# A change to a kernel

A Trainium2 kernel in raw Bass for eight cores. Each change is traced through the code before it is run; then its result is given, and at the end why.

## The inputs

From the reference program:

~~~python
D_MODEL = 1024
BATCH = 1
SEQ = 16384
DEPTH = 1
N_MEM = 256
D_MIX = D_MODEL
D_A = D_MIX // 2
D_B = D_MIX - D_A
CONV_A_W = 3
CONV_B_W = 31
D_IN_ALL = 3 * D_A + 2 * D_B
XA_HEADS = 4
XA_HEAD_DIM = D_MODEL // XA_HEADS
D_FF = int(math.ceil((8 * D_MODEL / 3) / 256) * 256)
RMS_EPS = 1e-6
LN_EPS = 1e-5
kernel_name = "hybrid_parallel_conv_groups_xattn_swiglu"
def setup_inputs(seed: int = 0) -> dict:
    key = jax.random.key(seed)
    ks = jax.random.split(key, 24)
    f32 = jnp.float32
    def w(k, shape, fan_in):
        return jax.random.normal(k, shape, f32) * (fan_in ** -0.5)
    def gain(k, n):
        return jnp.ones((n,), f32) + 0.05 * jax.random.normal(k, (n,), f32)
    return {
        "x": jax.random.normal(ks[0], (BATCH, SEQ, D_MODEL), f32),
        "mem": jax.random.normal(ks[1], (BATCH, N_MEM, D_MODEL), f32),
        "mix_pre_g": gain(ks[2], D_MODEL),
        "w_mix_in": w(ks[3], (D_MODEL, D_IN_ALL), D_MODEL),
        "conv_a_w": w(ks[4], (CONV_A_W, D_A), CONV_A_W),
        "conv_b_w": w(ks[5], (CONV_B_W, D_B), CONV_B_W),
        "conv_b_b": 0.02 * jax.random.normal(ks[6], (D_B,), f32),
        "ln_b_g": gain(ks[7], D_B),
        "ln_b_b": 0.02 * jax.random.normal(ks[8], (D_B,), f32),
        "w_mix_out": w(ks[9], (D_MIX, D_MODEL), D_MIX),
        "mix_post_g": gain(ks[10], D_MODEL),
        "xa_pre_g": gain(ks[11], D_MODEL),
        "mem_norm_g": gain(ks[12], D_MODEL),
        "w_q": w(ks[13], (D_MODEL, XA_HEADS * XA_HEAD_DIM), D_MODEL),
        "w_k": w(ks[14], (D_MODEL, XA_HEADS * XA_HEAD_DIM), D_MODEL),
        "w_v": w(ks[15], (D_MODEL, XA_HEADS * XA_HEAD_DIM), D_MODEL),
        "w_o": w(ks[16], (XA_HEADS * XA_HEAD_DIM, D_MODEL), XA_HEADS * XA_HEAD_DIM),
        "xa_post_g": gain(ks[17], D_MODEL),
        "ffn_pre_g": gain(ks[18], D_MODEL),
        "w_gate": w(ks[19], (D_MODEL, D_FF), D_MODEL),
        "w_up": w(ks[20], (D_MODEL, D_FF), D_MODEL),
        "w_down": w(ks[21], (D_FF, D_MODEL), D_FF),
        "ffn_post_g": gain(ks[22], D_MODEL),
    }
~~~

## The kernel

This version passes the check below. Parts that the changes do not touch are left out, as marked.

~~~python
from contextlib import ExitStack
import numpy as np
import concourse.bass as bass
import concourse.mybir as mybir
from concourse.bass_utils import run_bass_kernel_spmd
F32 = mybir.dt.float32
BF16 = mybir.dt.bfloat16
ALU = mybir.AluOpType
AF = mybir.ActivationFunctionType
AX = mybir.AxisListType
NCORES = 8
D = 1024
SEQ = 16384
TPC = SEQ // NCORES
NB = TPC // 128
FT = 512
NF = TPC // FT
HALO = 32
# ... lines 19 to 21 left out
P = 16
TAU = TPC // P
HT = HALO // P
TW = HT + TAU
COLS = P * TW
NQ = 5
QW = COLS // NQ
GC = 128 // P
NG = 512 // GC
# ... lines 31 to 34 left out
SM_LNG = 12
SM_LNB = 16
SM_G2 = 20
# ... lines 38 to 40 left out
SM_N = 52
SB_BASE = 17408
SB_END = 229344
class Waits:
# ... lines 45 to 47 left out
    def wait_ge(self, sem, v):
        if self.passed.get(sem.name, 0) < v:
            self.e.wait_ge(sem, v)
            self.passed[sem.name] = v
def build_program():
    nc = bass.Bass("TRN2", target_bir_lowering=False)
    dr = lambda name, shape, kind="ExternalInput", dt=F32: nc.dram_tensor(name, shape, dt, kind=kind).ap()
# ... lines 55 to 60 left out
    gain_d = dr("gains", [4, 128, D])
# ... lines 62 to 70 left out
    wo_d = dr("w_o", [128, 8, D])
# ... lines 72 to 76 left out
    GN_MIXPOST, GN_XAPOST, GN_FFPRE, GN_FFPOST = range(4)
    MUL, ADD, POW = ALU.mult, ALU.add, ALU.pow
    with ExitStack() as stack:
        def buf(name, shape, dt, off):
            nbytes = int(np.prod(shape[1:])) * (4 if dt == F32 else 2)
            assert SB_BASE + off + nbytes <= SB_END, (name, off)
            return nc.alloc_sbuf_tensor_at(name, list(shape), dt, offset=SB_BASE + off)
# ... lines 84 to 86 left out
        lns = buf("lns", [128, 160], F32, 41472)
        winc = buf("winc", [128, 4, 8, 256], BF16, 45056)
        ya = buf("ya", [128, NB, 4, 128], BF16, 45056)
        wsb = buf("wsb", [128, NG * ND * P], BF16, 204800)
        xTs = [buf("xTs%d" % i, [128, 8, QW], F32, o) for i, o in enumerate((61440, 77824, 91136))]
        zst = buf("zst", [128, NG, P, GC], BF16, 61440)
        yb = buf("yb", [128, NB, 4, 128], BF16, 61440)
        wconv = buf("wconv", [128, NG * ND, 128], BF16, 77824)
        sqs = buf("sq", [128, 8 * QW], F32, 104448)
# ... lines 96 to 105 stand in the diff
        hmT = buf("hmT", [128, 8, NMEM], BF16, 193824)
        ones = buf("ones", [128, 128], F32, 197920)
        zph = buf("zph", [128, NG, HT], BF16, 198432)
        mkb = buf("mkb", [128, GC], BF16, 198688)
        hh = buf("hh", [128, 8, HT, P], BF16, 198720)
# ... lines 111 to 119 stand in the diff
        xs = buf("xs", [128, 4, D], F32, 126976)
        h2T = buf("h2T", [128, 8, 128], BF16, 147456)
        pT = buf("pT", [128, 8, 128], BF16, 149504)
        pb = buf("pb", [128, 2, D], BF16, 151552)
        G3 = buf("G3", [128, D], F32, 155648)
# ... lines 125 to 139 left out
        sm = buf("sm", [128, SM_N], F32, o)
# ... lines 141 to 147 left out
        pp = [stack.enter_context(nc.psum_tensor("pp%d" % i, [128, 1024], F32)) for i in range(4)]
# ... lines 149 to 152 left out
        def sem(name):
            return stack.enter_context(nc.semaphore(name))
        l_xT = [[sem("l_xT%d_%d" % (i, k)) for k in range(5)] for i in range(3)]
        l_wc = [sem("l_wc%d" % c) for c in range(4)]
        l_wg = [sem("l_wg%d" % k) for k in range(4)]
        l_wb = sem("l_wb")
        l_wk, l_wv, l_wq, l_wo, l_wout = sem("l_wk"), sem("l_wv"), sem("l_wq"), sem("l_wo"), sem("l_wout")
        l_gu = [sem("l_gu%d" % j) for j in range(NJ)]
        l_wd = [sem("l_wd%d" % j) for j in range(NJ // 2)]
        l_x = [sem("l_x%d" % s) for s in range(8)]
        s_x = [sem("s_x%d" % s) for s in range(8)]
        l_sm, l_id, l_cb, l_wsm, l_zT, s_zh = (sem(n) for n in ("l_sm", "l_id", "l_cb", "l_wsm", "l_zT", "s_zh"))
        l_g1, l_g2, l_g3, l_g4 = sem("l_g1"), sem("l_g2"), sem("l_g3"), sem("l_g4")
        p_r, p_cv, p_glu, p_h, p_kv, p_b, p_zt, p_conv, p_nt = (sem(n) for n in (
            "p_r", "p_cv", "p_glu", "p_h", "p_kv", "p_b", "p_zt", "p_conv", "p_nt"))
        p_A, p_B, p_out, p_ta, p_sc, p_tp, p_t3, p_gu = (sem(n) for n in (
            "p_A", "p_B", "p_out", "p_ta", "p_sc", "p_tp", "p_t3", "p_gu"))
        a_sq, a_lg, a_r, a_cv, a_glu, a_kv, a_cat, a_zt, a_yb, a_am, a_bm = (sem(n) for n in (
            "a_sq", "a_lg", "a_r", "a_cv", "a_glu", "a_kv", "a_cat", "a_zt", "a_yb", "a_am", "a_bm"))
        a_sqp, a_sqa, a_sq3, a_exp, a_ta, a_t3, a_sg = (sem(n) for n in (
            "a_sqp", "a_sqa", "a_sq3", "a_exp", "a_ta", "a_t3", "a_sg"))
# ... lines 174 to 184 stand in the diff
        CVO += [(q, c) for q in range(2, NQ) for c in range(4)]
# ... lines 186 to 193 stand in the diff
        def ev_slot(n):
            return EVI[n] % 3
        def ev_used(n):
# ... lines 197 to 203 stand in the diff
            if 0 <= s - 3 < NB:
                OUTO.append(NB + s - 3)
            if 0 <= s - 4 < NB:
# ... lines 207 to 216 left out
                DXO.append(s)
            if 0 <= s - 2 < NB:
# ... lines 219 to 226 stand in the diff
        DXO += list(range(2 * NB, 3 * NB))
        for t in range(NF):
# ... lines 229 to 231 left out
        TO += [("f", B) for B in range(4, NB)]
        OUTI, RI, DXI = order(OUTO), order(RS), order(DXO)
        TBANK = {n: i % 2 for i, n in enumerate(TO)}
        PO = [("c",) + u for u in CVO]
        for n in GS:
            if n[0] == "kv":
                PO += [("kv", n[1], 0), ("kv", n[1], 1)]
            elif n[0] == "b":
# ... lines 240 to 250 stand in the diff
                PO.append(("gu", 0, 3))
            if 0 <= s - 3 < NB:
                PO.append(("p", NB + s - 3))
        for t in range(NF):
            PO += [("gu", t, j) for j in range(4 if t == 0 else 0, NJ)] + [("p", 2 * NB + 4 * t + b) for b in range(4)]
        PAIR = {n: 1 + i % 3 for i, n in enumerate(PO)}
        assert len(PAIR) == len(PO)
# ... lines 258 to 263 left out
        HS.update({("f", B): B % 2 for B in range(4, NB)})
        last, HS_BEFORE = {}, {}
        for n in HSO + [("f", B) for B in range(4, NB)]:
# ... lines 267 to 297 left out
            i = (RI[n] - 1) % NST
            return st[:, i, 0:1], st[:, i, 2:3]
# ... lines 300 to 306 stand in the diff
            return [(0, 2), (2, 4), (4, 6), (6, 7), (7, 8)] if t < 3 else [(0, 2), (2, 4), (4, 6), (6, 8)]
        def squares(t, k):
# ... lines 309 to 321 left out
        def pe_program(e):
# ... lines 323 to 344 left out
            def t8(src, n, freed):
                h = tbank(n, freed)
                q.wait_ge(d_c, C_IDENT)
# ... lines 348 to 350 left out
            def R(t):
                h = tbank(("R", t), (a_lg, t + 1))
                q.wait_ge(d_c, C_ONES)
                q.wait_ge(*summed(t, len(pieces(t))))
                mm(pp[0][:, h * 512:h * 512 + qn(t)], ones[:], acc[:, t % 2, 0:qn(t)], 0, 1).then_inc(p_r, 1)
            def cv_unit(t, c):
# ... lines 357 to 360 left out
                for n, kc in [(n, kc) for kc in range(8) for n in range(2)]:
                    q.wait_ge(d_h, 8 * t + kc + 1)
# ... lines 363 to 368 left out
            def glu(b):
# ... lines 370 to 374 left out
                if b is None:
                    q.wait_ge(d_c, C_HH)
                for n in range(2):
# ... lines 378 to 381 left out
                    i.then_inc(p_glu, 1)
                held[p] = ((a_glu, GI[n0]), (d_z, GI[n0]))
            def halo_z():
                p = pair(("hzp",))
                q.wait_ge(l_zT, 16 * HT)
                q.wait_ge(d_c, C_IDENT)
# ... lines 388 to 393 left out
            def kv(v):
                q.wait_ge(l_wv if v else l_wk, 16)
                q.wait_ge(d_h, 8 * NQ + 8)
                for h in range(2):
                    p = pair(("kv", v, h))
                    for e4 in range(4):
# ... lines 400 to 402 left out
                        for kc in range(8):
                            i = mm(pp[p][:, e4 * 256:(e4 + 1) * 256], wkv[:, kc, ec * 128:(ec + 1) * 128], hmT[:, kc, :], kc, 8)
                        i.then_inc(p_kv, 1)
                    held[p] = ((a_kv, 2 * v + h + 1), (a_kv, 2 * v + h + 1))
            def b_unit(c):
                q.wait_ge(l_wb, 16)
                for h in range(2):
                    p = pair(("b", c, h))
                    for n in range(2):
                        free(p, n)
                        s = 8 * h + 4 * n
                        for kc in range(8):
                            i = mm(pp[p][:, n * 512:(n + 1) * 512].rearrange("p (s t) -> p s t", t=TAU), winb[:, c, kc, :],
# ... lines 416 to 421 stand in the diff
                   (a_zt, k + 1)).then_inc(p_zt, 1)
# ... lines 423 to 429 stand in the diff
                        free(p, gg // 4)
                        q.wait_ge(d_wc, g // 4 + 1)
                    for d in range(ND):
                        i = mm(pp[p][:, gg * 128:(gg + 1) * 128], zp[:, g, HT - d:HT - d + TAU],
                               wconv[:, g * ND + d, :], d, ND)
                i.then_inc(p_conv, 1)
                held[p] = ((d_conv, k + 1), (d_conv, k + 1))
# ... lines 437 to 443 stand in the diff
                p = pair(("p", b))
                q.wait_ge(l_wout, 16)
                for n in range(2):
                    free(p, n)
                    for kc in range(8):
                        if kc < 4:
                            q.wait_ge(d_ya, 2 * kc + b // 8 + 1)
                            y = ya[:, b, kc, :]
                        else:
                            q.wait_ge(a_yb, 4 * (b // 4) + kc - 3)
                            y = yb[:, b, kc - 4, :]
                        i = mm(pp[p][:, n * 512:(n + 1) * 512], y, w_out[:, kc, n * 512:(n + 1) * 512], kc, 8)
                i.then_inc(p_out, 1)
                held[p] = ((d_t, DXI[b]), (d_t, DXI[b]))
            def a_mm(dc):
                p = pair(("A", dc))
                q.wait_ge(l_wq, 16)
                q.wait_ge(a_kv, 2)
# ... lines 462 to 467 left out
                i.then_inc(p_A, 1)
                fr = am_done(dc)
                held[p] = (fr, fr)
            def b_mm(rc):
                p = pair(("B", rc))
                q.wait_ge(l_wo, 16)
                q.wait_ge(a_kv, 4)
                for n in range(2):
                    free(p, n)
                    for e2 in range(2):
                        ec = 2 * (rc // 2) + e2
                        i = mm(pp[p][:, n * 512:(n + 1) * 512], VT[:, ec, (rc % 2) * 128:(rc % 2 + 1) * 128],
                               wo[:, ec, n * 512:(n + 1) * 512], e2, 2)
                i.then_inc(p_B, 1)
                fr = (d_bm, rc // 2 + 1) if rc % 2 else (a_bm, rc // 2 + 1)
                held[p] = (fr, fr)
# ... lines 484 to 486 left out
            def t3(B):
                q.wait_ge(d_h3, B + 1)
                t8(lambda kc: hst[HS[("f", B)]][:, kc * 128:(kc + 1) * 128], ("f", B), (a_t3, B + 1)).then_inc(p_t3, 1)
# ... lines 490 to 497 stand in the diff
                        m = mm(pp[p][:, n * 512:(n + 1) * 512], h2T[:, kc, :], Am[:, kc, n * 512:(n + 1) * 512], kc, 8)
                m.then_inc(p_sc, 1)
# ... lines 500 to 503 left out
            def attn(i):
                p = pair(("p", NB + i))
                q.wait_ge(d_pT, i + 1)
                q.wait_ge(a_bm, 4)
                q.wait_ge(d_bm, 4)
                for n in range(2):
                    free(p, n)
                    for kc in range(8):
                        m = mm(pp[p][:, n * 512:(n + 1) * 512], pT[:, kc, :], Bm[:, kc, n * 512:(n + 1) * 512], kc, 8)
# ... lines 513 to 525 left out
            def down(t, b):
                n0 = 2 * NB + 4 * t + b
                p = pair(("p", n0))
                for j in range(NJ):
                    q.wait_ge(d_a, NJ * t + j + 1)
                    q.wait_ge(l_wd[j // 2], 16)
                    for n in range(2):
                        if j == 0:
                            free(p, n)
                        m = mm(pp[p][:, n * 512:(n + 1) * 512], actb[:, acslot(j), b * 128:(b + 1) * 128],
# ... lines 536 to 543 left out
            for n in GS:
                if n[0] == "g":
                    glu(n[1])
                elif n[0] == "hz":
                    glu(None)
                elif n[0] == "hzp":
                    halo_z()
                elif n[0] == "kv":
# ... lines 552 to 586 stand in the diff
                    scores(s - 2)
                if s == 18:
# ... lines 589 to 598 left out
        def act_program(e):
            q = Waits(e)
            squared = [(a_sq, 0)]
            def junk_free(sem, v):
                q.wait_ge(*squared[0])
                squared[0] = (sem, v)
            def square(t, part=None):
                n = qn(t)
                for k, (k0, k1) in enumerate(pieces(t)):
# ... lines 608 to 610 left out
                    if t:
                        q.wait_ge(*summed(t - 1, takes(t - 1, k1 - 1 if t < NQ else 7)))
                    e.activation(out=sqs[:, k0 * n:k1 * n].rearrange("p (k n) -> p k n", n=n), in_=xTs[t % 3][:, k0:k1, 0:n],
                                 func=AF.Square).then_inc(a_sq, 1)
            def rstd_cols(t):
                n = qn(t)
                q.wait_ge(p_r, t + 1)
                q.wait_ge(d_c, C_EPS)
                if t >= 2:
                    q.wait_ge(d_h, 8 * (t - 1))
                e.activation(out=Rb[:, t % 2, 0:n], in_=pp[0][:, (t % 2) * 512:(t % 2) * 512 + n], func=AF.Ln,
                             bias=epsc[:, 1:2]).then_inc(a_lg, 1)
                q.wait_ge(a_lg, t + 1)
                e.activation(out=Rb[:, t % 2, 0:n], in_=Rb[:, t % 2, 0:n], func=AF.Exp, scale=-0.5).then_inc(a_r, 1)
# ... lines 625 to 627 left out
            def cv_ev(t, c):
# ... lines 629 to 631 left out
                e.activation(out=ev[:, ev_slot(n), 0:QW], in_=pp[PAIR[n]][:, 0:QW], func=AF.Copy).then_inc(a_cv, 1)
            def glu_ev(n):
                m = 128 if n[0] == "g" else HALO
                ev_free(n)
                q.wait_ge(p_glu, 2 * GI[n] - 1)
                e.activation(out=ev[0:m, ev_slot(n), :], in_=pp[PAIR[n]][0:m, 0:512], func=AF.Tanh, scale=0.5).then_inc(a_glu, 1)
            def kv_out(v):
                for h in range(2):
                    q.wait_ge(p_kv, 8 * v + 4 * h + 4)
                    q.wait_ge(d_wc, 16 if v else 0)
                    e.activation(out=(VT if v else KT)[:, h * 4:(h + 1) * 4, :], in_=pp[PAIR[("kv", v, h)]][:, :].rearrange(
                        "p (a n) -> p a n", a=4), func=AF.Copy).then_inc(a_kv, 1)
            def tap(c):
                q.wait_ge(o_cv, c + 1)
                if c:
                    q.wait_ge(d_ya, 2 * c)
# ... lines 648 to 655 stand in the diff
                                     "p (r t) -> p r t", t=TAU), func=AF.Silu,
                                 scale=sm[:, SM_LNG + c:SM_LNG + c + 1],
                                 bias=sm[:, SM_LNB + c:SM_LNB + c + 1]).then_inc(a_yb, 1)
            def post_sq(n):
# ... lines 660 to 663 left out
                e.activation(out=sgb[:, :] if n >= 2 * NB else junk[:, :], in_=pp[PAIR[("p", n)]][:, :], func=AF.Square,
                             scale=1.0 / 32.0, accum_out=rst(("p", n))[0]).then_inc(a_sqp, 1)
            def sqa(i):
                q.wait_ge(d_x, DXI[i])
                junk_free(a_sqa, i + 1)
                e.activation(out=junk[:, :], in_=xtile(("r", i)), func=AF.Square, scale=1.0 / 32.0,
                             accum_out=rst(("a", i))[0]).then_inc(a_sqa, 1)
            def sq3(B):
                if B < 4:
                    q.wait_ge(d_x, DXI[NB + B])
                    junk_free(a_sq3, B + 1)
                    e.activation(out=junk[:, :], in_=xtile(("r", B)), func=AF.Square, scale=1.0 / 32.0,
                                 accum_out=rst(("f", B))[0]).then_inc(a_sq3, 1)
                    return
                q.wait_ge(*loaded(("f", B)))
                q.wait_ge(*hs_read(HS_BEFORE[("f", B)]))
                e.activation(out=hst[HS[("f", B)]], in_=xtile(("f", B)), func=AF.Square, scale=1.0 / 32.0,
                             accum_out=rst(("f", B))[0]).then_inc(a_sq3, 1)
            def tac(i):
# ... lines 683 to 685 left out
                e.activation(out=h2T[:, :, :], in_=tbv(TBANK[("a", i)]).rearrange("p (k n) -> p k n", n=128),
                             func=AF.Copy).then_inc(a_ta, 1)
            def t3c(B):
                q.wait_ge(p_t3, B + 1)
# ... lines 690 to 693 left out
                e.activation(out=h3[t % 2][:, :, b * 128:(b + 1) * 128], in_=tbv(TBANK[("f", B)]).rearrange(
                    "p (k n) -> p k n", n=128), func=AF.Copy).then_inc(a_t3, 1)
            def softmax_exp(i):
# ... lines 697 to 700 left out
                for hd in range(4):
                    e.activation(out=pb[:, i % 2, hd * 256:(hd + 1) * 256], in_=pp[PAIR[("s", i)]][:, hd * 256:(hd + 1) * 256],
                                 func=AF.Exp, bias=mx[:, m, hd:hd + 1], accum_out=mx[:, m, 4 + hd:5 + hd]).then_inc(a_exp, 1)
            def silu_gu(t, j):
# ... lines 705 to 710 left out
                e.activation(out=sg[:, j % 2, :], in_=pp[PAIR[("gu", t, j)]][:, 0:512], func=AF.Silu).then_inc(a_sg, 1)
# ... lines 712 to 728 left out
            for t in range(2, NQ):
# ... lines 730 to 733 left out
                if t + 2 <= NQ:
                    square(t + 2, (0, 1))
                cv_ev(t, 3)
                if t + 2 <= NQ:
# ... lines 738 to 740 left out
            for n in GS:
                if n[0] in ("g", "hz"):
# ... lines 743 to 754 stand in the diff
            def am(dc):
# ... lines 756 to 767 stand in the diff
                if 0 <= s - 2 < NB:
                    tac(s - 2)
                if 0 <= s - 5 < 4:
                    t3c(s - 5)
                if s < NB:
# ... lines 773 to 788 stand in the diff
                    silu_gu(0, 3)
            for t in range(NF):
# ... lines 791 to 799 left out
        def dve_program(e):
# ... lines 801 to 821 left out
            def h_cols(t, k0, k1):
# ... lines 823 to 825 left out
                for kc in range(k0, k1):
                    g = (SM_GX if t < NQ else SM_GM) + kc
                    out = hT[:, kc, t * QW:(t + 1) * QW] if t < NQ else hmT[:, kc, :]
                    stt(out, xTs[t % 3][:, kc, 0:n], sm[:, g:g + 1], Rb[:, t % 2, 0:n], MUL, MUL).then_inc(d_h, 1)
            def cv_mul(t, c):
# ... lines 831 to 834 left out
                tt(cvx[:, c, o:o + QW], pp[PAIR[n]][:, 512:512 + QW], ev[:, ev_slot(n), 0:QW], MUL).then_inc(d_cv, 1)
            def glu_z(n):
                q.wait_ge(a_glu, GI[n])
                q.wait_ge(p_glu, 2 * GI[n])
                if n[0] == "g":
                    stt(zst[:, :, n[1], :], ev[:, ev_slot(n), :].rearrange("p (g c) -> p g c", c=GC), 1.0,
                        pp[PAIR[n]][:, 512:1024].rearrange("p (g c) -> p g c", c=GC), ADD, MUL).then_inc(d_z, 1)
                else:
                    stt(zh[:, :], ev[0:HALO, ev_slot(n), :], 1.0, pp[PAIR[n]][0:HALO, 512:1024], ADD, MUL).then_inc(d_z, 1)
            def build_wc(part):
# ... lines 845 to 848 left out
                q.wait_ge(d_c, C_MASK)
                q.wait_ge(p_r, NQ + 1)
                tt(wconv[:, a:a + gd, :].rearrange("p a (r c) -> p (a r) c", r=P),
                   mkb[:, :].unsqueeze(1).broadcast_to([128, R, GC]),
                   wsb[:, a * P:a * P + R].unsqueeze(2).broadcast_to([128, R, GC]), MUL).then_inc(d_wc, 1)
            def conv_a(c, k):
                if k == 1:
                    q.wait_ge(a_cat, c + 1)
                else:
                    q.wait_ge(d_cat, 2 * c + 1)
                ct = cat[:, :].rearrange("p (s t) -> p s t", t=TAU)
                stt(ct, cvx[:, c, :].rearrange("p (s t) -> p s t", t=TW)[:, k:k + P, HT:TW],
                    sm[:, SM_CAW + k * 4 + c:SM_CAW + k * 4 + c + 1], ct, MUL, ADD).then_inc(d_cat, 1)
            def b_mul(c, half=None):
                q.wait_ge(d_cat, 2 * c + 2)
                for h in (0, 1) if half is None else (half,):
                    q.wait_ge(p_b, 2 * c + h + 1)
                    tt(ya[:, 8 * h:8 * h + 8, c, :], pp[PAIR[("b", c, h)]][:, :].rearrange("p (s t) -> p s t", t=TAU),
                       cat[:, h * 1024:(h + 1) * 1024].rearrange("p (s t) -> p s t", t=TAU), MUL).then_inc(d_ya, 1)
            def stats(n):
                q.wait_ge(d_conv, 8)
                for r in range(4 * n, 4 * n + 4):
                    e.bn_stats(out=lns[:, r * 6:r * 6 + 6], in_=zc[:, r, :]).then_inc(d_st, 1)
                for r in range(4 * n, 4 * n + 4):
                    q.wait_ge(d_st, r + 1)
                    e.bn_aggr(out=lns[:, 96 + 2 * r:98 + 2 * r], in_=lns[:, r * 6:r * 6 + 6]).then_inc(d_ag, 1)
            def nbias(n):
                q.wait_ge(o_ln, n + 1)
                mv = lns[:, 96 + 8 * n:104 + 8 * n].rearrange("p (r k) -> p r k", k=2)
                stt(lns[:, 144 + 4 * n:148 + 4 * n], mv[:, :, 0], -1.0, lns[:, 128 + 4 * n:132 + 4 * n], MUL, MUL).then_inc(d_nb, 1)
            def norm(n):
                q.wait_ge(d_nb, n + 1)
                for r in range(4 * n, 4 * n + 4):
                    e.tensor_scalar(out=zc[:, r, :], in0=zc[:, r, :], scalar1=lns[:, 128 + r:129 + r],
                                    scalar2=lns[:, 144 + r:145 + r], op0=MUL, op1=ADD).then_inc(d_ln, 1)
            def post_gain(n, g, lg):
# ... lines 885 to 890 left out
                tt(tm_of(n)[:, :], pp[PAIR[("p", n)]][:, :], g[:, :], MUL).then_inc(d_t, 1)
            def post_add(n, x):
# ... lines 893 to 895 left out
                stt(xtile(x), tm_of(n)[:, :], rst(("p", n))[1], xtile(x), MUL, ADD).then_inc(d_x, 1)
            def ha(i):
# ... lines 898 to 901 left out
                e.tensor_scalar(out=hst[HS[("a", i)]], in0=xtile(("r", i)), scalar1=rst(("a", i))[1], scalar2=None,
                                op0=MUL).then_inc(d_ha, 1)
            def h3x(B):
                q.wait_ge(o_r, RI[("f", B)])
# ... lines 906 to 909 left out
                stt(hst[HS[("f", B)]], xtile(("r", B) if B < 4 else ("f", B)), rst(("f", B))[1], G2[:, :], MUL, MUL).then_inc(d_h3, 1)
# ... lines 911 to 919 left out
            def act_mul(t, j):
# ... lines 921 to 927 left out
                tt(actb[:, acslot(j), :], pp[PAIR[("gu", t, j)]][:, 512:1024], sg[:, j % 2, :], MUL).then_inc(d_a, 1)
            e.memset(ones[:], 1.0 / D).then_inc(d_c, 1)
            e.memset(epsc[:, 0:1], -0.5).then_inc(d_c, 1)
            e.memset(epsc[:, 1:2], RMS_EPS).then_inc(d_c, 1)
# ... lines 932 to 937 left out
            e.tensor_copy(out=ident[:], in_=idf[:]).then_inc(d_c, 1)
# ... lines 939 to 953 left out
            for t in range(2, NQ):
# ... lines 955 to 960 left out
            q.wait_ge(d_h, 8 * NQ)
            e.tensor_copy(out=hh[:, :, :, :], in_=hT[:, :, :].rearrange("p k (s t) -> p k t s", t=TW)[:, :, 0:HT, :]).then_inc(d_c, 1)
            e.tensor_copy(out=mkb[:], in_=sm[:, SM_MASK:SM_MASK + GC]).then_inc(d_c, 1)
# ... lines 964 to 970 stand in the diff
                    glu_z(n)
# ... lines 972 to 977 stand in the diff
                    build_wc(part)
                    part += 1
# ... lines 980 to 994 stand in the diff
                tt(zc[:, :, k * 64:(k + 1) * 64].rearrange("p r (g c) -> p g r c", c=GC),
# ... lines 996 to 1021 stand in the diff
                if 0 <= s - 4 < NB:
                    post_gain(NB + s - 4, G3, l_g3)
# ... lines 1024 to 1026 left out
                elif s < 19:
                    act_mul(0, s - NB)
                if 0 <= s - 3 < NB:
                    q.wait_ge(p_tp, s - 2)
# ... lines 1031 to 1042 stand in the diff
                    q.wait_ge(p_sc, s - 1)
                    e.tensor_reduce(out=mx[:, (s - 2) % 4, 0:4], in_=pp[PAIR[("s", s - 2)]][:, :].rearrange(
# ... lines 1045 to 1050 stand in the diff
                for j in range(NJ):
                    if t or j >= 4:
                        act_mul(t, j)
# ... lines 1054 to 1059 left out
        def pool_program(e):
            q = Waits(e)
            steps = [0]
            def rstd(n):
# ... lines 1064 to 1066 left out
                elif n[0] == "a":
# ... lines 1068 to 1074 left out
                q.wait_ge(d_c, C_POW)
# ... lines 1076 to 1088 left out
            def edge(c):
                q.wait_ge(d_cv, CI[(NQ - 1, c)])
                v = cvx[:, c, :].rearrange("p (s t) -> p s t", t=TW)
                e.tensor_copy(out=v[:, 0:2, HT:TW], in_=v[:, P:P + 2, HT - 1:TW - 1]).then_inc(o_cv, 1)
            def ln_rstd(n):
                mv = lns[:, 96 + 8 * n:104 + 8 * n].rearrange("p (r k) -> p r k", k=2)
                r = lns[:, 128 + 4 * n:132 + 4 * n]
                q.wait_ge(d_ag, 4 * n + 4)
                e.tensor_scalar(out=r, in0=mv[:, :, 1], scalar1=LN_EPS, scalar2=None, op0=ADD).then_inc(o_le, 1)
                q.wait_ge(o_le, n + 1)
                e.tensor_tensor(out=r, in0=r, in1=epsc[:, 0:1].broadcast_to([128, 4]), op=POW).then_inc(o_ln, 1)
# ... lines 1100 to 1118 left out
            add_squares(NQ)
            for c in range(4):
# ... lines 1121 to 1135 stand in the diff
                    rstd(("p", NB + s - 4))
# ... lines 1137 to 1144 stand in the diff
                if s == 16:
                    for m in (5, 6, 7, 8):
                        load_wd(m)
                if s == 18:
                    q.wait_ge(p_sc, NB)
                    for m in (1, 2, 3, 4):
                        load_wd(m)
                if 0 <= s - 4 < 4:
# ... lines 1153 to 1158 stand in the diff
            load_wd(0)
            for m in (9, 10):
                q.wait_ge(*stored(("x2", 12 + m - 9)))
# ... lines 1162 to 1168 left out
        def sp_program(e):
# ... lines 1170 to 1176 left out
            def columns(t):
                n = qn(t)
                for k, (k0, k1) in enumerate(pieces(t)):
                    src = xT_d[t, :, k0:k1, :] if t < NQ else memT_d[:, k0:k1, :]
                    e.dma_start(out=xTs[t % 3][:, k0:k1, 0:n], in_=src).then_inc(l_xT[t % 3][k], 16)
            columns(0)
            e.dma_start(out=sm[:], in_=small_d).then_inc(l_sm, 16)
# ... lines 1184 to 1187 left out
            for t in range(3, NQ + 1):
                q.wait_ge(d_h, 8 * (t - 2))
                columns(t)
            q.wait_ge(d_z, GI[("hz",)])
            for t in range(HT):
                e.dma_start(out=zh_d[t:t + 1, :].rearrange("t (s c) -> (t s) c", c=512), in_=zh[t * P:(t + 1) * P, :]).then_inc(s_zh, 16)
            q.wait_ge(s_zh, 16 * HT)
# ... lines 1195 to 1212 stand in the diff
                store(("x2", i), x2_d[i])
                if i + 8 < NB:
# ... lines 1215 to 1220 left out
            e.dma_start(out=G4[:], in_=gain_d[GN_FFPOST]).then_inc(l_g4, 16)
            for t in range(NF):
                if t + 1 < NF:
                    for b in range(4):
                        B = 4 * t + 4 + b
                        q.wait_ge(*stored(("x2", B)))
                        if t == 0:
                            q.wait_ge(*stored(("x2", 8 + b)))
                        else:
                            q.wait_ge(*stored(("out", B - 8)))
                        load(("f", B), x2_d[B])
                for b in range(4):
                    B = 4 * t + b
                    q.wait_ge(*stored(("x2", B)))
                    if t + 1 < NF:
                        q.wait_ge(d_h3, B + 5)
                    else:
                        q.wait_ge(*stored(("out", B - 4)))
                    load(("o", B), x2_d[B])
                    if b >= 2:
                        q.wait_ge(d_x, DXI[2 * NB + B - 2])
# ... lines 1242 to 1316 left out
~~~

## The check

Each version is built for the chip and then run in the instruction-level simulator with its race detector on. The run must end, and the outputs must be finite and agree with the reference within bounds. A version can fail by a data race, a semaphore race, a deadlock, NaN or inf, wrong values, a read of memory that it has not written, or a refusal by the build. The simulator fills memory that was never written with NaN and refuses most reads of bytes that still belong to an earlier tile. The race detector takes semaphore waits and drains, with what follows from them, as order. Queue order serves between TensorE's matmuls and transposes, except in the row-tile case below; on another engine it does not order a compute instruction's write after an earlier compute instruction's read, whatever the distance. It also counts as data races, when nothing orders them, two engines on one PSUM bank and 32-partition quadrant, reads included; two matmuls from different row tiles of one tiling mode into one bank and quadrant; and two Pool instructions in which different Q7 cores both read or both write the same 16 partitions, the cores being counted from each operand's start partition. A wait on an engine's compute instruction covers its earlier compute instructions. Most reads of SBUF or PSUM bytes last written under another tensor's name are refused, padding included.

## Change 1, to the kernel above

~~~diff
--- before.py
+++ after.py
@@ -96,10 +96,11 @@
         acc = buf("acc", [128, 2, 2 * QW], F32, 117760)
         zT = buf("zT", [HT, NG, P, GC], BF16, 110592)
         wkv = buf("wkv", [128, 8, D], BF16, 126976)
-        zp = buf("zp", [128, NG, TW], BF16, 126976)
-        wo = buf("wo", [128, 8, D], BF16, 126976)
+        zp = buf("zp", [128, NG, TW], BF16, 0)
+        wqT = buf("wqT", [128, 8, D], BF16, 126976)
         wing = buf("wing", [128, 8, D], BF16, 143616)
-        zc = buf("zc", [128, P, 512], BF16, 143616)
+        zc = buf("zc", [128, P, 512], BF16, 16640)
+        wo = buf("wo", [128, 8, D], BF16, 143616)
         cvx = buf("cvx", [128, 4, (2 + P) * TW], BF16, 160000)
         ev = buf("ev", [128, 3, 512], F32, 178720)
         cat = buf("cat", [128, TPC], F32, 184864)
@@ -111,9 +112,8 @@
         zh = buf("zh", [HALO, 512], BF16, 199232)
         KT = buf("KT", [128, 8, NMEM], BF16, 200704)
         idf = buf("idf", [128, 128], F32, 200704)
-        cb = buf("cb_s", [128, 512], F32, 204800)
+        cb = buf("cb_s", [128, 512], F32, 42112)
         VT = buf("VT", [128, 8, NMEM], BF16, 206848)
-        wqT = buf("wqT", [128, 8, D], BF16, 77824)
         Bm = buf("Bm", [128, 8, D], BF16, 77824)
         Am = buf("Am", [128, 8, D], BF16, 94208)
         w_out = buf("w_out_s", [128, 8, D], BF16, 110592)
@@ -174,11 +174,11 @@
         o_ac, o_cv, o_e, o_r, o_le, o_ln = (sem(n) for n in ("o_ac", "o_cv", "o_e", "o_r", "o_le", "o_ln"))
         d_c, d_ac, d_h, d_cv, d_z, d_wc, d_cat, d_ya = (sem(n) for n in (
             "d_c", "d_ac", "d_h", "d_cv", "d_z", "d_wc", "d_cat", "d_ya"))
-        d_conv, d_st, d_ag, d_nb, d_ln, d_am, d_bm = (sem(n) for n in (
-            "d_conv", "d_st", "d_ag", "d_nb", "d_ln", "d_am", "d_bm"))
+        d_conv, d_st, d_ag, d_nb, d_ln, d_am, d_bm, a_ln = (sem(n) for n in (
+            "d_conv", "d_st", "d_ag", "d_nb", "d_ln", "d_am", "d_bm", "a_ln"))
         d_t, d_x, d_ha, d_max, d_rec, d_p, d_pT, d_h3, d_a = (sem(n) for n in (
             "d_t", "d_x", "d_ha", "d_max", "d_rec", "d_p", "d_pT", "d_h3", "d_a"))
-        C_ONES, C_POW, C_EPS, C_IDENT, C_HH, C_MASK, C_G2, C_ZPH, C_ZP0 = range(1, 10)
+        C_ONES, C_POW, C_EPS, C_IDENT, C_HH, C_MASK, C_G2, C_ZPH, C_ZP0, C_ZP1 = range(1, 11)
         def order(names):
             return {n: i + 1 for i, n in enumerate(names)}
         CVO = [(0, 0), (0, 1), (0, 2), (1, 0), (1, 1), (1, 2), (0, 3), (1, 3)]
@@ -186,8 +186,8 @@
         CI = order(CVO)
         RAFTER = {(0, 2): 1, (0, 3): 2, (2, 1): 3, (3, 1): 4, (4, 1): 5}
         GS = [("g", 0), ("g", 1), ("g", 2), ("hz",), ("g", 3), ("g", 4), ("kv", 0), ("g", 5), ("g", 6), ("b", 0),
-              ("g", 7), ("g", 8), ("hzp",), ("g", 9), ("g", 10), ("g", 11), ("b", 1), ("g", 12), ("g", 13),
-              ("g", 14), ("g", 15), ("b", 2), ("kv", 1)]
+              ("g", 7), ("g", 8), ("hzp",), ("g", 9), ("g", 10), ("b", 1), ("g", 11), ("g", 12), ("g", 13), ("b", 2),
+              ("g", 14), ("kv", 1), ("g", 15), ("b", 3)]
         GI = order([n for n in GS if n[0] in ("g", "hz")])
         EV = [("c",) + u for u in CVO] + [n for n in GS if n[0] in ("g", "hz")]
         EVI = order(EV)
@@ -197,7 +197,8 @@
             return (d_z, GI[n]) if n in GI else (d_cv, CI[n[1:]])
         STEPS = range(20)
         OUTO, RS, TO, DXO = [], [], [("R", q) for q in range(6)], []
-        TO += [("z", k) for k in range(8)] + [("n", 0, 0), ("n", 0, 1), ("n", 1, 0), ("n", 1, 1)]
+        TO += [("z", k) for k in range(8)] + [("n", 0, 0), ("n", 0, 1)]
+        NSTEP = {2: 1, 5: 2, 7: 3}
         for s in STEPS:
             if s < NB:
                 OUTO.append(s)
@@ -219,8 +220,8 @@
                 TO.append(("a", s - 2))
             if 0 <= s - 5 < 4:
                 TO.append(("f", s - 5))
-            if s in (0, 1):
-                TO += [("n", s + 2, 0), ("n", s + 2, 1)]
+            if s in NSTEP:
+                TO += [("n", NSTEP[s], 0), ("n", NSTEP[s], 1)]
             if 0 <= s - 3 < NB:
                 TO.append(("p", s - 3))
         OUTO += list(range(2 * NB, 3 * NB))
@@ -240,11 +241,9 @@
                 PO += [("b", n[1], 0), ("b", n[1], 1)]
             else:
                 PO.append(n)
-        PO += [("conv", k) for k in range(8)] + [("b", 3, 0), ("b", 3, 1)] + [("A", dc) for dc in range(8)]
+        PO += [("conv", k) for k in range(8)] + [("A", dc) for dc in range(8)] + [("B", rc) for rc in range(8)]
         for s in range(19):
             PO.append(("p", s) if s < NB else ("gu", 0, s - NB))
-            if s in (1, 2):
-                PO += [("B", 4 * (s - 1) + k) for k in range(4)]
             if 0 <= s - 2 < NB:
                 PO.append(("s", s - 2))
             if s == 18:
@@ -300,7 +299,7 @@
         def tm_of(n):
             return tms[n // NB % 2]
         def am_done(dc):
-            return (d_am, (dc - 3) // 2) if dc in (5, 7) else (a_am, (1, 2, 3, 4, 5, 0, 6, 0)[dc])
+            return (d_am, 1) if dc == 5 else (a_am, dc + 1 if dc < 5 else dc)
         def qn(q):
             return QW if q < NQ else NMEM
         def pieces(t):
@@ -416,6 +415,8 @@
                                    hcols(kc, s, s + 4, HT, TW), kc, 8)
                     i.then_inc(p_b, 1)
                     held[p] = ((d_ya, 2 * c + h + 1), (d_ya, 2 * c + h + 1))
+                    if (c, h) == (3, 0):
+                        z_t(0)
             def z_t(k):
                 q.wait_ge(d_z, len(GI))
                 t8(lambda g: zst[:, 8 * k + g, :, :].rearrange("p s c -> p (s c)"), ("z", k),
@@ -423,7 +424,7 @@
             def conv(k):
                 p = pair(("conv", k))
                 q.wait_ge(a_zt, k + 1)
-                q.wait_ge(d_c, C_ZP0)
+                q.wait_ge(d_c, C_ZP1 if k else C_ZP0)
                 for gg in range(8):
                     g = k * 8 + gg
                     if gg % 4 == 0:
@@ -437,7 +438,7 @@
             def n_t(n, h):
                 def block(i):
                     c, r = 2 * h + i // 4, 4 * n + i % 4
-                    q.wait_ge(d_ln, r + 1)
+                    q.wait_ge(*((d_ln, r + 1) if n < 2 else (a_ln, r - 7)))
                     return zc[:, r, c * 128:(c + 1) * 128]
                 t8(block, ("n", n, h), (a_yb, 4 * n + 2 * h + 2)).then_inc(p_nt, 1)
             def outproj(b):
@@ -490,8 +491,8 @@
             def scores(i):
                 p = pair(("s", i))
                 q.wait_ge(a_ta, i + 1)
-                q.wait_ge(a_am, 6)
-                q.wait_ge(d_am, 2)
+                q.wait_ge(a_am, 7)
+                q.wait_ge(d_am, 1)
                 for n in range(2):
                     free(p, n)
                     for kc in range(8):
@@ -552,35 +553,31 @@
                     kv(n[1])
                 else:
                     b_unit(n[1])
-            z_t(0)
             z_t(1)
             for k in range(8):
                 conv(k)
                 if k + 2 < 8:
                     z_t(k + 2)
-            b_unit(3)
             for dc in range(8):
-                if dc == 1:
-                    n_t(0, 0)
-                    n_t(0, 1)
                 a_mm(dc)
-            n_t(1, 0)
-            n_t(1, 1)
+            n_t(0, 0)
+            n_t(0, 1)
+            for rc in range(8):
+                b_mm(rc)
             for s in range(19):
+                if s == 2:
+                    outproj(s)
                 if 0 <= s - 2 < NB:
                     ta(s - 2)
                 if 0 <= s - 5 < 4:
                     t3(s - 5)
-                if s < NB:
+                if s < NB and s != 2:
                     outproj(s)
-                else:
+                elif s >= NB:
                     gu(0, s - NB)
-                if s in (0, 1):
-                    n_t(s + 2, 0)
-                    n_t(s + 2, 1)
-                if s in (1, 2):
-                    for rc in range(4 * (s - 1), 4 * s):
-                        b_mm(rc)
+                if s in NSTEP:
+                    n_t(NSTEP[s], 0)
+                    n_t(NSTEP[s], 1)
                 if 0 <= s - 3 < NB:
                     tp(s - 3)
                 if 0 <= s - 2 < NB:
@@ -648,8 +645,13 @@
                 e.activation(out=cat[:, :].rearrange("p (s t) -> p s t", t=TAU),
                              in_=cvx[:, c, :].rearrange("p (s t) -> p s t", t=TW)[:, 0:P, HT:TW], func=AF.Identity,
                              scale=sm[:, SM_CAW + c:SM_CAW + c + 1]).then_inc(a_cat, 1)
-            def silu(n):
-                for c in range(4):
+            def norm(n):
+                q.wait_ge(d_nb, n + 1)
+                for r in range(4 * n, 4 * n + 4):
+                    e.activation(out=zc[:, r, :], in_=zc[:, r, :], func=AF.Identity, scale=lns[:, 128 + r:129 + r],
+                                 bias=lns[:, 144 + r:145 + r]).then_inc(a_ln, 1)
+            def silu(n, cs=range(4)):
+                for c in cs:
                     q.wait_ge(p_nt, 2 * n + c // 2 + 1)
                     e.activation(out=yb[:, 4 * n:4 * n + 4, c, :],
                                  in_=tbv(TBANK[("n", n, c // 2)])[:, (c % 2) * 512:(c % 2 + 1) * 512].rearrange(
@@ -743,12 +745,11 @@
                     glu_ev(n)
                 elif n[0] == "kv":
                     kv_out(n[1])
-                elif n[0] == "b":
+                elif n[0] == "b" and n[1] < 3:
                     tap(n[1] + 1)
             for k in range(8):
                 q.wait_ge(p_zt, k + 1)
-                q.wait_ge(a_kv, 4)
-                q.wait_ge(p_kv, 16)
+                q.wait_ge(p_b, 8 if k else 7)
                 e.activation(out=zp[:, k * 8:(k + 1) * 8, HT:TW], in_=tbv(TBANK[("z", k)]).rearrange("p (g t) -> p g t", t=TAU),
                              func=AF.Copy).then_inc(a_zt, 1)
             q.wait_ge(d_c, C_G2)
@@ -756,12 +757,17 @@
                 q.wait_ge(p_A, dc + 1)
                 e.activation(out=Am[:, dc, :], in_=pp[PAIR[("A", dc)]][:, :], func=AF.Copy,
                              scale=sm[:, SM_G2 + dc:SM_G2 + dc + 1]).then_inc(a_am, 1)
-            am(0)
-            am(1)
-            silu(0)
-            for dc in (2, 3, 4, 6):
+            def bm(rc):
+                q.wait_ge(p_B, rc + 1)
+                e.activation(out=Bm[:, rc, :], in_=pp[PAIR[("B", rc)]][:, :], func=AF.Copy).then_inc(a_bm, 1)
+            for dc in (0, 1, 2, 3, 4, 6, 7):
                 am(dc)
-            silu(1)
+            bm(0)
+            silu(0, (0, 1))
+            bm(2)
+            silu(0, (2, 3))
+            bm(4)
+            bm(6)
             for s in STEPS:
                 if 0 <= s - 4 < NB:
                     post_sq(NB + s - 4)
@@ -773,16 +779,14 @@
                     post_sq(s)
                 elif s < 19:
                     silu_gu(0, s - NB)
-                if s in (0, 1):
-                    silu(s + 2)
                 if 0 <= s - 4 < 4:
                     sq3(s - 4)
-                if s in (1, 2):
-                    for rc in (4 * (s - 1), 4 * (s - 1) + 2):
-                        q.wait_ge(p_B, rc + 1)
-                        e.activation(out=Bm[:, rc, :], in_=pp[PAIR[("B", rc)]][:, :], func=AF.Copy).then_inc(a_bm, 1)
                 if s < NB:
                     sqa(s)
+                if s in NSTEP:
+                    silu(NSTEP[s])
+                if s in (4, 6):
+                    norm(s // 2)
                 if 0 <= s - 2 < NB:
                     softmax_exp(s - 2)
                 if s == 18:
@@ -964,7 +968,7 @@
             e.tensor_scalar(out=sm[:, SM_G2:SM_G2 + 8], in0=sm[:, SM_G2:SM_G2 + 8], scalar1=1.0 / 16, scalar2=None,
                             op0=MUL).then_inc(d_c, 1)
             parts = {("g", 2): 1, ("g", 3): 1, ("g", 4): 1, ("kv", 0): 2, ("g", 5): 1, ("g", 6): 1, ("g", 7): 1, ("g", 8): 1,
-                     ("g", 9): 1, ("g", 10): 2, ("g", 11): 1, ("g", 12): 1, ("g", 13): 1, ("b", 1): 1}
+                     ("hzp",): 1, ("g", 9): 1, ("b", 1): 1, ("g", 10): 1, ("g", 11): 1, ("g", 12): 1, ("g", 13): 1}
             part = 0
             for n in GS:
                 if n[0] in ("g", "hz"):
@@ -972,6 +976,14 @@
                 elif n[0] == "hzp":
                     q.wait_ge(p_h, 1)
                     e.tensor_copy(out=zph[:, :, :], in_=pp[PAIR[n]][:, 0:NG * HT].rearrange("p (g t) -> p g t", t=HT)).then_inc(d_c, 1)
+                elif n == ("b", 3):
+                    q.wait_ge(p_b, 7)
+                    q.wait_ge(d_c, C_ZPH)
+                    e.tensor_copy(out=zp[:, 0:8, 0:HT], in_=zph[:, 0:8, :]).then_inc(d_c, 1)
+                    b_mul(3, 0)
+                    q.wait_ge(p_b, 8)
+                    e.tensor_copy(out=zp[:, 8:NG, 0:HT], in_=zph[:, 8:NG, :]).then_inc(d_c, 1)
+                    b_mul(3, 1)
                 elif n[0] == "b":
                     b_mul(n[1])
                 for k in range(parts.get(n, 0)):
@@ -980,15 +992,15 @@
                 if n == ("g", 1):
                     conv_a(0, 1)
                     conv_a(0, 2)
-                elif n == ("g", 9):
+                elif n == ("g", 8):
                     conv_a(1, 1)
                     conv_a(1, 2)
-                elif n == ("g", 14):
+                elif n == ("g", 12):
                     conv_a(2, 1)
                     conv_a(2, 2)
-            q.wait_ge(p_kv, 16)
-            q.wait_ge(d_c, C_ZPH)
-            e.tensor_copy(out=zp[:, :, 0:HT], in_=zph[:, :, :]).then_inc(d_c, 1)
+                elif n == ("kv", 1):
+                    conv_a(3, 1)
+                    conv_a(3, 2)
             q.wait_ge(l_cb, 16)
             for k in range(8):
                 q.wait_ge(p_conv, k + 1)
@@ -996,26 +1008,22 @@
                    pp[PAIR[("conv", k)]][:, :].rearrange("p (g r c) -> p g r c", r=P, c=GC),
                    cb[:, k * 64:(k + 1) * 64].rearrange("p (g c) -> p g c", c=GC).unsqueeze(2).broadcast_to(
                        [128, 8, P, GC]), ADD).then_inc(d_conv, 1)
-                if k in (1, 4):
-                    conv_a(3, 1 if k == 1 else 2)
+            def bm(rc):
+                q.wait_ge(p_B, rc + 1)
+                e.tensor_copy(out=Bm[:, rc, :], in_=pp[PAIR[("B", rc)]][:, :]).then_inc(d_bm, 1)
             stats(0)
-            b_mul(3, 0)
+            q.wait_ge(p_A, 6)
+            e.tensor_scalar(out=Am[:, 5, :], in0=pp[PAIR[("A", 5)]][:, :], scalar1=sm[:, SM_G2 + 5:SM_G2 + 6],
+                            scalar2=None, op0=MUL).then_inc(d_am, 1)
             nbias(0)
             norm(0)
-            b_mul(3, 1)
             stats(1)
+            bm(1)
+            bm(3)
             nbias(1)
             norm(1)
-            for dc in (5, 7):
-                q.wait_ge(p_A, dc + 1)
-                e.tensor_scalar(out=Am[:, dc, :], in0=pp[PAIR[("A", dc)]][:, :], scalar1=sm[:, SM_G2 + dc:SM_G2 + dc + 1],
-                                scalar2=None, op0=MUL).then_inc(d_am, 1)
-            stats(2)
-            nbias(2)
-            norm(2)
-            stats(3)
-            nbias(3)
-            norm(3)
+            bm(5)
+            bm(7)
             for s in STEPS:
                 if 0 <= s - 3 < NB:
                     p_norm(s - 3)
@@ -1031,12 +1039,10 @@
                     if s > 3:
                         q.wait_ge(p_out, OUTI[NB + s - 4])
                     e.tensor_copy(out=pT[:, :, :], in_=tbv(TBANK[("p", s - 3)]).rearrange("p (k n) -> p k n", n=128)).then_inc(d_pT, 1)
-                if s in (1, 2):
-                    for rc in (4 * (s - 1) + 1, 4 * (s - 1) + 3):
-                        q.wait_ge(p_B, rc + 1)
-                        e.tensor_copy(out=Bm[:, rc, :], in_=pp[PAIR[("B", rc)]][:, :]).then_inc(d_bm, 1)
                 if s < NB:
                     post_add(s, ("r", s))
+                if s in (4, 6):
+                    nbias(s // 2)
                 if 0 <= s - 4 < 4:
                     h3x(s - 4)
                 if 0 <= s - 2 < NB:
@@ -1045,6 +1051,8 @@
                         "p (h n) -> p h n", h=4), axis=AX.X, op=ALU.max, negate=True).then_inc(d_max, 1)
                 if s < NB:
                     ha(s)
+                if s in (3, 5):
+                    stats((s + 1) // 2)
                 if s == 18:
                     act_mul(0, 3)
             for t in range(NF):
@@ -1121,15 +1129,15 @@
                 edge(c)
             q.wait_ge(p_kv, 8)
             e.dma_start(out=wkv[:], in_=wv_d).then_inc(l_wv, 16)
-            q.wait_ge(p_conv, 3)
+            q.wait_ge(p_kv, 16)
             e.dma_start(out=wqT[:], in_=wq_d).then_inc(l_wq, 16)
+            q.wait_ge(p_glu, 2 * len(GI))
+            e.dma_start(out=wo[:], in_=wo_d).then_inc(l_wo, 16)
             q.wait_ge(p_conv, 8)
             e.dma_start(out=w_out[:], in_=wout_d).then_inc(l_wout, 16)
-            e.dma_start(out=wo[:], in_=wo_d).then_inc(l_wo, 16)
-            for n in range(4):
-                ln_rstd(n)
-            q.wait_ge(p_b, 8)
-            GUL = {s: [s - 1] for s in range(1, 12)}
+            ln_rstd(0)
+            ln_rstd(1)
+            GUL = {1: [0], 2: [1], 3: [2], 4: [3], 8: [4, 5], 9: [6, 7], 10: [8, 9], 11: [10]}
             GUL.update({12: [11, 15], 13: [12, 16], 14: [13], 15: [17], 16: [14, 18]})
             for s in STEPS:
                 if 0 <= s - 4 < NB:
@@ -1137,8 +1145,8 @@
                 if s < NB:
                     rstd(("p", s))
                 for j in GUL.get(s, []):
-                    if j == 10:
-                        q.wait_ge(d_ln, 16)
+                    if j == 4:
+                        q.wait_ge(p_nt, 8)
                     if j >= 11:
                         q.wait_ge(p_out, OUTI[4 * ((j - 11) % 4) + 3])
                     load_gu(j)
@@ -1153,6 +1161,8 @@
                     rstd(("f", s - 4))
                 if s < NB:
                     rstd(("a", s))
+                if s in (3, 5):
+                    ln_rstd((s + 1) // 2)
             q.wait_ge(p_out, OUTI[2 * NB - 1])
             for j in range(19, NJ):
                 load_gu(j)
@@ -1195,18 +1205,18 @@
             q.wait_ge(p_r, NQ + 1)
             for t in range(HT):
                 e.dma_start(out=zT[t:t + 1, :, :, :], in_=zh_d[t:t + 1, :].rearrange("t (s g c) -> t g s c", g=NG, c=GC)).then_inc(l_zT, 16)
-            q.wait_ge(d_wc, 16)
+            q.wait_ge(d_h, 8 * NQ + 8)
             e.dma_start(out=cb[:], in_=cb_d).then_inc(l_cb, 16)
             q.wait_ge(d_cat, 8)
             e.dma_start(out=G1[:], in_=gain_d[GN_MIXPOST]).then_inc(l_g1, 16)
             q.wait_ge(d_ya, 8)
             for b in range(4):
                 load(("r", b), x_d[b])
-            q.wait_ge(p_nt, 8)
-            e.dma_start(out=G3[:], in_=gain_d[GN_XAPOST]).then_inc(l_g3, 16)
-            q.wait_ge(p_B, 8)
+            q.wait_ge(p_A, 8)
             for b in range(4, 8):
                 load(("r", b), x_d[b])
+            q.wait_ge(p_B, 8)
+            e.dma_start(out=G3[:], in_=gain_d[GN_XAPOST]).then_inc(l_g3, 16)
             e.dma_start(out=G2[:], in_=gain_d[GN_FFPRE]).then_inc(l_g2, 16)
             for i in range(NB):
                 q.wait_ge(d_x, DXI[NB + i])
~~~

### Trace

**Step 1. Hunks in order.**
- Buffers: zp moves to 0, zc to 16640, cb to 42112, wqT to 126976, wo to 143616.
- Semaphores: `a_ln` and `C_ZP1` (10) are added.
- `GS` puts b1 after g10, b2 after g13, then g14, kv1, g15, b3.
- `TO` and `NSTEP`: groups n=1,2,3 move to steps 2, 5, 7 on pp[0].
- `PO`: the B units follow A; b3 joins `GS`.
- `am_done`: DVE keeps dc 5 only.
- PE: z_t(0) runs between the halves of b3, conv waits C_ZP1, n_t waits `a_ln` for n≥2, scores wait 7 and 1, loops are reordered.
- ACT: `norm` is added, `silu` is split, `bm` is added, the zp wait becomes p_b, silu moves after sqa.
- DVE: build_wc parts, zph copy split in two, conv_a(3) early, `bm`, stats and nbias inside the steps.
- Pool: waits of the wq and wo loads, GUL, ln_rstd inside the steps.
- SP: waits of cb, r4 to r7 and G3.

**Step 2. Does zp at 0 overwrite something still read?** zp is 64·130·2 = 16640 bytes. The same bytes are presumably hT (8·2080·2 = 33280), whose definition is left out. For k=0, ACT writes zp[:, 0:8], bytes 0 to 2080, after `p_b` 7. b_unit(3) with h=1 reads from column 8·130 = 1040, which is byte 2080 of row kc=0, so the two touch without overlapping. All other k wait for p_b 8. The DVE halves `zp[:, 0:8, 0:HT]` and `zp[:, 8:NG, 0:HT]` wait for 7 and 8 likewise. g15 precedes b3 on the PE, so a p_b wait covers it.

**Step 3. Are all zp bytes written before conv reads them?** conv reads columns 0 to 129. HT:TW comes with a_zt k+1, and 0:HT with d_c 9 for k=0 and 10 afterwards. d_c order is ZPH (hzp), then two copies at b3, matching 8, 9, 10.

**Step 4. zc at 16640 to 33024.** Its first write follows `p_conv` 1, behind all b_unit and glu matmuls on the PE. conv reads zp only, which ends at 16640. This closes.

**Step 5. The wqT and wo loads.** wqT replaces wkv after p_kv 16, which is two kv units of eight. wo replaces wing after p_glu 34 = 2·17. wo reaches over h2T, pT, pb and G3. h2T, pT and pb are written behind PE work issued after all b_mm, and G3 waits for p_B 8. r4 to r7 wait for p_A 8, behind the reads of wqT.

**Step 6. build_wc count.** The parts are g2, g3, g4 (3), kv0 (5), g5 to g8 (9), hzp 10, g9 11, b1 12, g10 to g13 16. kv_out(1) waits for d_wc 16, reached before kv1 on DVE. zT overlaps wconv from block 128, inside part 10 counted from zero; that part is built at g9, after DVE has passed `p_h` 1.

**Step 7. Early d_cat 8.** conv_a(3,2) now ends at kv1, before g15 uses ev slot 37 % 3 = 1. The G1 load waits only for d_cat 8. The address of G1 is left out, so an overlap with ev cannot be settled here.

**Step 8. Chain before the steps.** A units: ACT takes seven, DVE takes dc 5, and scores wait for 7 and 1. n_t(0) needs d_ln 4, which comes after DVE's Am5, nbias(0) and norm(0). bm(0), bm(2), bm(4), bm(6) on ACT and the odd ones on DVE follow p_B. No circle shows here.

**Step 9. GUL.** j = 0 to 3 load early. Slots of 4096 bytes would put them inside the dead zp. j=4 waits for `p_nt` 8, which covers zc and the last lns read through a_ln 8. The offsets are left out, but p_nt 8 comes at s=7 and the load at s=8.

**Step 10. stats, ln_rstd, nbias, norm for n=2.** DVE stats(2) ends step 3; Pool ln_rstd(2) waits for d_ag 12 at the end of its step 3; DVE nbias(2) in step 4 waits for o_ln 3; ACT norm(2) in step 4 waits for d_nb 3. ACT's sqa(4) needs post_add(4), which DVE issues before nbias(2). The order is acyclic. n_t(2) reads a_ln at r−7 = 1 to 4, which agrees.

**Step 11. Can silu after sqa stall the transposes?** First at s=2: TO gains a0, n10, n11 and no p, since s−3 is negative. PE runs outproj(2), ta(0), n_t(1). ACT runs tac(0), post_sq(2), sqa(2), silu(1). DVE reaches post_add(2) with no p_tp wait. No circle.

**Step 12. Step s=5.** TO gains, in order, ("a",3), ("f",0), ("n",2,0), ("n",2,1), ("p",2). `TBANK = {n: i % 2 ...}` puts ("p",2) two places after ("n",2,0), so both have the same half of pp[0]. n_t(2,0) is registered with freed `(a_yb, 4 * n + 2 * h + 2)` = a_yb 10, given by silu(2) for c=0 and c=1. The body of tbank is left out; its freed argument is the event the next holder of that half must await. tp(2) therefore needs a_yb 10.

Where is silu(2) on ACT? The step runs post_sq(17), tac(3), t3c(0), post_sq(5), sq3(1), `sqa(s)`, and only then `silu(NSTEP[s])`. sqa(5) begins with `q.wait_ge(d_x, DXI[i])`, i=5, which is DVE's post_add(5).

Where is post_add(5) on DVE? `q.wait_ge(p_tp, s - 2)`, p_tp 3, stands with the pT copy before `post_add(s, ("r", s))`. p_tp 3 is given by tp(2) on the PE.

So tp(2) waits for silu(2), silu(2) stands behind sqa(5), sqa(5) waits for post_add(5), and post_add(5) stands behind the wait for tp(2).

**Step 13. Can anything break the circle?** d_x increments follow DXO, and only post_add gives them, so DXI[5] cannot be reached early. a_yb stands at 8 after silu(0) and silu(1), and nothing else increments it. The Trainium skill says ScalarE and VectorE queues are strict FIFO and that TensorE matmuls start and complete in program order, so no engine steps past its blocked instruction. In the old order silu ran at s=0 and 1, before sqa and before any tp. s=7 would form the same ring with n30 and p4.

**Step 14. If tbank did not wait.** tp(2) would then overwrite a half that silu(2) still has to read, a race instead. Both readings fail, but the freed argument points to the wait.

**Step 15. Weighing.** The ring at s=5 is independent of timing. The G1 question of step 7 is only possible and rests on an unseen address. The forecast is a deadlock of PE, ACT and DVE in step 5.

Verdict before the run: it deadlocks (chance of passing: 4 in 100).

### Result

The version deadlocked.

~~~text
DeadlockException: Deadlock detected!
simulate(): machine quiescent with 5 timeline(s) still parked — deadlock:
  Core 0: ACT waits for DVE, DVE waits for PE, PE waits for ACT.
  Core 0: ACT is stuck at I-5680 (EventSemaphore, just before kernel.py:671): d_x (Sem246) is 7 and must be >= 8. DVE I-6753 (TensorScalarPtr, kernel.py:807) would add 1, but comes 5 instructions after I-6748, where DVE is stuck; 40 more instructions would add to it.
  Core 0: DVE is stuck at I-6748 (EventSemaphore, just before kernel.py:1041): p_tp (Sem202) is 2 and must be >= 3. PE I-1918 (Matmult, kernel.py:348) would add 1, but comes 8 instructions after I-1910, where PE is stuck; 13 more instructions would add to it.
  Core 0: PE is stuck at I-1910 (EventSemaphore, just before kernel.py:348): a_yb (Sem213) is 8 and must be >= 10. ACT I-5684 (Activation, kernel.py:656) would add 1, but comes 4 instructions after I-5680, where ACT is stuck; 7 more instructions would add to it.
  Core 0: PL is stuck at I-7702 (EventSemaphore, just before kernel.py:1079): a_sqa (Sem217) is 5 and must be >= 6. ACT I-5682 (Activation, kernel.py:671) would add 1, but comes 2 instructions after I-5680, where ACT is stuck; 10 more instructions would add to it.
  Core 0: SP is stuck at I-8071 (EventSemaphore, just before kernel.py:1183): d_h3 (Sem252) is 1 and must be >= 2. DVE I-6756 (TensorScalarPtr, kernel.py:807) would add 1, but comes 8 instructions after I-6748, where DVE is stuck; 14 more instructions would add to it.
~~~

## Trying a fix

Step 12 found this ring. ACT stands in sqa(5) at d_x 7 of 8, DVE before the pT copy at p_tp 2 of 3, PE at a_yb 8 of 10 for tp(2). Pool and SP wait downstream. Issuing silu before sqa cuts it at steps 5 and 7.

~~~diff
--- before.py
+++ after.py
@@ -782,8 +782,8 @@
                 if 0 <= s - 4 < 4:
                     sq3(s - 4)
+                if s in NSTEP:
+                    silu(NSTEP[s])
                 if s < NB:
                     sqa(s)
-                if s in NSTEP:
-                    silu(NSTEP[s])
                 if s in (4, 6):
                     norm(s // 2)
~~~

silu(2) now needs only n_t(2), which rests on norm(2) from step 4 and on tac(3) and t3c(0), both earlier on ACT. It then raises a_yb to 10 before sqa(5); step 7 works alike. The sq3(1) ahead of it needs d_x 7, already reached at the stop. No count or buffer changes. The remaining risk is a hidden race, such as the early G1 load at an unseen address. Chance of passing: 77 in 100.

The patched version passed the check.

The passing run confirms that the ring is gone in steps 5 and 7; a chip was not run. The patch cures it, keeps the bank wait and adds no wait. It gives up only the change's placing of `silu` behind `sqa`. The forecast's "raises a_yb to 10" is short: `silu(2)` has four increments, passing 10 with its second and ending at 12. No race over G1 was reported.

## Why change 1 failed

The half of pp[0] that ("n",2,0) fills passes to ("p",2), and `t8(block, ("n", n, h), (a_yb, 4 * n + 2 * h + 2))` makes that hand-over wait for its reader. So no wait ahead of the reader, on its own engine, may depend on the next user of the half.

In the earlier passing kernel `silu(s + 2)` ran at `s` 0 and 1, ahead of `sqa` and before any `tp`, which kept this rule.

A chip would hang too: the waits are real instructions in each engine's stream, and the Trainium skill's page on debugging hangs lists unsatisfiable semaphore waits as a cause.

The trace in hindsight. Step 12 decided it. The left-out body of `tbank` was inferred there from its freed argument; the message confirms the wait and so disposes of step 14's alternative.

Step 6 is false in "b1 12, g10 to g13 16": `GS` has g10 before b1, so g10 makes 12, b1 13, and g11 to g13 16. The total of 16 stands.

Step 2's "reads from column 8·130 = 1040" and step 9's slots of 4096 bytes rest on left-out lines. The printed call passes `HT, TW` to `hcols`, which points to column 1042 instead; zp's first 2080 bytes are clear of the reads either way. Step 4's "conv reads zp only" is false as written, since `conv` also reads `wconv`; that buffer starts at 77824, clear of zc, so the step's conclusion stands. Step 7's doubt about G1 belongs to lines that the patch leaves alone, and the patched version passes the check with them. The second ring of step 13, at `s` = 7, was not reached in the failing version; the same move removes it.

To carry over. When a reader that frees a shared PSUM half moves into a pipelined step, list its engine's waits ahead of it and follow each one back through the other engines: none may depend on the next user of that half.
